# A change to a kernel

A Trainium2 kernel in raw Bass. Each change is traced through the code before it is run; then its result is given, and at the end why.

## The inputs

From the reference program:

~~~python
D_MODEL = 1024
BATCH = 1
SEQ = 1024
DEPTH = 2
DEC_BATCH = 1
DEC_SEQ = 32
PAST_LEN = 128
CHUNK = 64
N_EVEN = (DEPTH + 1) // 2
N_ODD = DEPTH // 2
PLE_DIM = 256
NORM_EPS = 1e-6
NEG_INF = -1e30
CONV_W = 4
A_WIDTH = D_MODEL // 2
A_BLOCKS = 8
A_BLK = A_WIDTH // A_BLOCKS
RG_C = 8.0
B_HEADS = 8
B_KV_HEADS = 2
B_HEAD_DIM = 64
B_GROUPS = B_HEADS // B_KV_HEADS
B_Q = B_HEADS * B_HEAD_DIM
B_KV = B_KV_HEADS * B_HEAD_DIM
WINDOW = 128
WIN_CHUNKS = WINDOW // CHUNK
L0_IN = 2 * A_WIDTH + B_Q + 2 * B_KV
L0_MIX = A_WIDTH + B_Q
C_WIDTH = D_MODEL
C_HEADS = 4
C_HEAD_DIM = C_WIDTH // C_HEADS
C_QK_BLK = 4
L1_IN = 3 * C_WIDTH + 2 * C_HEADS
D_FF = ((8 * D_MODEL + 3 * 256 - 1) // (3 * 256)) * 256
kernel_name = 'hybrid_streaming_rglru_swa_mlstm_step'
~~~

The reference program's inputs, by name, type and shape:

~~~text
x_prompt: float32 [1, 1024, 1024]
x_sample: float32 [1, 32, 1024]
cache_a_conv: float32 [1, 1, 3, 512]
state_a_h: float32 [1, 1, 512]
cache_b_k: float32 [1, 1, 128, 2, 64]
cache_b_v: float32 [1, 1, 128, 2, 64]
cache_c_conv: float32 [1, 1, 3, 1024]
state_c_C: float32 [1, 1, 4, 256, 256]
state_c_n: float32 [1, 1, 4, 256]
state_c_m: float32 [1, 1, 4]
p_prompt: float32 [2, 1, 1024, 256]
p_sample: float32 [2, 1, 32, 256]
norm_mix_g: float32 [2, 1024]
norm_ffn_g: float32 [2, 1024]
final_g: float32 [1024]
ab_w_in: float32 [1, 1024, 1792]
ab_conv_w: float32 [1, 4, 512]
ab_conv_b: float32 [1, 512]
ab_w_r: float32 [1, 8, 64, 64]
ab_b_r: float32 [1, 512]
ab_w_i: float32 [1, 8, 64, 64]
ab_b_i: float32 [1, 512]
ab_lambda: float32 [1, 512]
ab_sinks: float32 [1, 8]
ab_w_out: float32 [1, 1024, 1024]
c_w_in: float32 [1, 1024, 3080]
c_b_gate: float32 [1, 8]
c_conv_w: float32 [1, 4, 1024]
c_conv_b: float32 [1, 1024]
c_w_q: float32 [1, 256, 4, 4]
c_w_k: float32 [1, 256, 4, 4]
c_norm_g: float32 [1, 1024]
c_w_out: float32 [1, 1024, 1024]
ffn_w_in: float32 [2, 1024, 5632]
ffn_w_out: float32 [2, 2816, 1024]
ple_w_proj: float32 [2, 256, 1024]
ple_w_gate: float32 [2, 1024, 1024]
~~~

## The kernel

This version passes the check below. Parts that the changes do not touch are left out, as marked.

~~~python
from contextlib import ExitStack
import numpy as np
import concourse.bass as bass
from concourse import mybir
F32 = mybir.dt.float32
F32R = mybir.dt.float32r
ALU = mybir.AluOpType
ACT = mybir.ActivationFunctionType
AX = mybir.AxisListType
ds = bass.ds
P = 128
D = 1024
KT = D // P
TP, TS = 1024, 32
TOK = TP + TS
NT = 3
TW = TOK // NT
# ... lines 18 to 22 left out
CA = UA - 3
SA = TP + 3
HD = 64
SLOTS = 11
NQ = 9
CH = 9
H = 4
HC = 256
UC = 3 + TP + 3 + P
CC = UC - 3
F_TILES = 22
FCH = F_TILES // 2
SLOPE = [2.0 ** -(h + 1) for h in range(8)]
# ... lines 36 to 44 left out
B1_OUT = B1_VO + 16
# ... lines 46 to 48 left out
NW = 4
# ... lines 50 to 57 left out
NVEC = (_at + 7) // 8 * 8
# ... lines 59 to 61 left out
        self.eng, self.sem, self.n = eng, sem, 0
    def mark(self, ins):
        ins.then_inc(self.sem, 1)
        self.n += 1
# ... lines 66 to 70 left out
def build(nc, I, O):
    with ExitStack() as ctx:
# ... lines 73 to 75 left out
        def sem(name):
            return ctx.enter_context(nc.semaphore(name))
# ... lines 78 to 108 left out
        ident = at("ident", o_vecs + NVEC + 128, [P, P])
# ... lines 110 to 138 left out
        uu = at("uu", o_x, [P, KT, UC])
        c = o_x + KT * UC
        cbd = at("cbd", c, [P, 2, KT, P])
# ... lines 142 to 145 left out
        cmask = at("cmask", c + 3892, [P, P])
        stage = at("stage", c + 4020, [P, 2, 2 * P])
        cq = at("cq", c + 4532, [P, KT, P])
        ck = at("ck", c + 5556, [P, KT, P])
        vb = at("vb", c + 6580, [P, H, HC + 1])
        ob = at("ob", c + 7608, [P, H, HC])
        cs = at("cs", c + 8632, [P, H, 2, HC + 1])
        kw = at("kw", c + 10688, [P, KT, P])
        dw = at("dw", c + 11712, [P, H, P])
        sw = at("sw", c + 12224, [P, H, P])
        hb = at("hb", c + 12736, [P, H, HC])
# ... lines 157 to 159 left out
        iq = at("iq", m + 14784, [P, H, HC + 1])
        st = at("st", m + 14576, [P, 128])
        rsmall = at("rsmall", m + 14576 + 128, [4, 64])
        ps = ctx.enter_context(nc.psum_tensor("ps", [P, 8, 512], F32))
        def bank(b, n=TW):
            return ps[:, b, 0:n]
# ... lines 166 to 198 left out
        c_sent = sem("c_sent")
# ... lines 200 to 211 left out
        dve_step = sem("dve_step")
# ... lines 213 to 263 left out
        dwm_ready = sem("dwm_ready")
# ... lines 265 to 269 left out
        num_done = sem("num_done")
        iq_ready = sem("iq_ready")
        num_read = sem("num_read")
        cup_done = sem("cup_done")
        cup_read = sem("cup_read")
        var_ready = sem("var_ready")
        sd_ready = sem("sd_ready")
        hb_ready = sem("hb_ready")
        htr_done = sem("htr_done")
        ch_ready = sem("ch_ready")
        cl_ready = sem("cl_ready")
# ... lines 281 to 292 stand in the diff
        by_tile = [(j, tt) for tt in range(NT) for j in range(4)]
        last_half = [(j, tt) for tt in range(NT) for j in range(4, 8)]
        TAIL = {"out0": by_tile + last_half}
        for name in ("gate0", "gate1"):
# ... lines 297 to 314 left out
        def in0_read(p):
            return FREE0["in0"] + max(u for u, (q, _) in enumerate(IN0) if q == p) + 1
# ... lines 317 to 320 left out
        def q_filled(n):
            last = (q_cols(n)[0] + q_cols(n)[1] - 1) // TW
# ... lines 323 to 348 left out
        def _(sp):
            for p, b in enumerate((0, 1, 2, 3, 4, 5, 10, 11, 12, 13, 6, 7, 8, 9)):
                sp.wait_ge(raw_free, p + 1)
                sp.dma_start(raw[:, p % NRAW, :], I["wstream"][b]).then_inc(raw_landed[p % NRAW], 16)
                if p == 3:
                    sp.dma_start(ua[:, :, 3 + TP:6 + TP], I["a_conv"]).then_inc(m0_in, 16)
                    sp.dma_start(lbd[:, :, :, :], I["lbd"]).then_inc(m0_in, 16)
                    sp.dma_start(ident[:, :], I["ident"]).then_inc(m0_in, 16)
                    sp.dma_start(kt[:, 9 * P:10 * P], I["kc"]).then_inc(m0_in, 16)
                    sp.dma_start(vtok[:, 9, :], I["vc"]).then_inc(m0_in, 16)
            for i in range(B_IN0 // NRAW, NBLK // NRAW):
                for j in range(NRAW):
                    sp.wait_ge(raw_free, NRAW * i + j + 1)
                    sp.dma_start(raw[:, j, :], I["wstream"][NRAW * i + j]).then_inc(raw_landed[j], 16)
            for tt in range(NT):
                sl = slice(tt * TW, (tt + 1) * TW)
                for k in range(0, KT, 4):
                    sp.wait_ge(xt_ready, 1 + KT * tt + k + 4)
                    sp.dma_start(O["yT"][:, k:k + 4, sl], ybuf[:, k:k + 4, sl]).then_inc(y_sent, 16)
            sp.wait_ge(y_sent, 16 * NT * 2)
        @block.gpsimd
        def _(pool):
            pool.memset(seeds[:, 0:1], 0.0).then_inc(raw_free, NRAW)
            pool.memset(seeds[:, 1:2], 0.0).then_inc(block_done, NW)
# ... lines 373 to 375 left out
            for j, s_ in enumerate((rt_ready, rstd_ready, ss_done, xt_ready, xl_ready, cl_ready, num_read, cup_read,
                                    hb_ready, htr_done, ple_added)):
                pool.memset(seeds[:, 8 + j:9 + j], 0.0).then_inc(s_, 1)
            for j in range(2):
                pool.memset(seeds[:, 20 + j:21 + j], 0.0).then_inc(stage_out[j], 16)
            pool.memset(seeds[:, 6:7], 0.0).then_inc(zero_ready, 1)
            zero = seeds[:, 6:7].to_broadcast([P, KT * P])
# ... lines 383 to 389 stand in the diff
                if b in later:
                    pool.wait_ge(xl_ready, 1 + later[b])
                if b == 6:
                    pool.wait_ge(uc_ready, 1)
# ... lines 394 to 403 left out
        def done_count(b):
            return b + 1 + NW
        @block.tensor
        def _(pe):
            def norm_sum(ni, tt):
                if ni == 0:
                    pe.wait_ge(in_added, added_at(tt))
                    src = sqsum_i
                else:
                    pe.wait_ge(sq_added, sums_at(ni, 12 + 4 * tt + 3))
                    src = tail_sums(ni)[0]
# ... lines 415 to 417 left out
            def tail_phase(phase, b0, ni, xl_at=None, last_chunk=None):
                for u, (j, tt) in enumerate(TAIL[phase]):
                    if u < SKIP[phase]:
                        continue
                    if last_chunk is not None and u == 2:
                        pe.wait_ge(cl_ready, 1 + 2 * (CH - 1))
                        transpose_h(last_chunk)
                    if last_chunk is not None and u == 4:
                        pe.wait_ge(cl_ready, 1 + 2 * CH)
                    pe.wait_ge(raw_free, split_count(b0 + j))
                    pe.wait_ge(acc_free, tail_free(phase, u) - 6)
                    slot = (b0 + j) % NW
                    for k in range(KT):
                        if xl_at is not None and j == 0:
                            pe.wait_ge(xl_ready, 1 + xl_at + KT * tt + k + 1)
                        mm = hilo(pe, bank(tail_bank(phase, u)), wh[:, slot, k, :], wl[:, slot, k, :],
                                  xh[:, k, tt * TW:(tt + 1) * TW], xl[:, k, tt * TW:(tt + 1) * TW],
                                  k == 0, k == KT - 1)
                    mm.then_inc(acc_done if tt < NT - 1 else block_done, 1)
# ... lines 437 to 439 left out
            def dense(slot, b, free, bank0, xl_at=None):
                pe.wait_ge(raw_free, split_count(b))
                for tt in range(NT):
                    pe.wait_ge(acc_free, free + tt + 1)
                    for k in range(KT):
                        if xl_at is not None:
                            pe.wait_ge(xl_ready, 1 + xl_at + KT * tt + k + 1)
                        mm = hilo(pe, bank((bank0 + tt) % 6), wh[:, slot, k, :], wl[:, slot, k, :],
                                  xh[:, k, tt * TW:(tt + 1) * TW], xl[:, k, tt * TW:(tt + 1) * TW],
                                  k == 0, k == KT - 1)
                    mm.then_inc(acc_done if tt < NT - 1 else block_done, 1)
# ... lines 451 to 464 left out
            def transpose_v():
                pe.wait_ge(acc_free, in0_read(5))
                pe.wait_ge(gate_out, 18)
                for j in range(9):
# ... lines 469 to 471 left out
                    mm = pe.transpose(ps[0:n, 6 + j // 4 % 2, (j % 4) * P:(j % 4 + 1) * P], vt[:, j * P:j * P + n], ident[:, :])
                    if j in (3, 7, 8):
                        mm.then_inc(vtr_done, 1)
            def unit(b, tt, out):
                pe.wait_ge(raw_free, split_count(b))
                slot = b % NW
                for k in range(KT):
                    mm = hilo(pe, out, wh[:, slot, k, :], wl[:, slot, k, :],
# ... lines 480 to 495 left out
            def scores(n):
# ... lines 497 to 502 left out
                for g in range(4):
                    for kvh in range(2):
                        half = slice(kvh * HD, (kvh + 1) * HD)
                        mm = pe.matmul(ps[0:w, 2 * kvh + g // 2, (g % 2) * 256:(g % 2) * 256 + 256],
# ... lines 507 to 509 left out
            def transpose_p(h):
# ... lines 511 to 516 left out
                for g in range(4):
                    for kk in range(2):
                        j = 2 * g + kk
                        mm = pe.transpose(ps[:, 4 + j // 4, (j % 4) * P:(j % 4) * P + w],
                                          ss[0:w, h % 2, g, kk * P:(kk + 1) * P], ident[0:w, 0:w])
                mm.then_inc(pt_done, 1)
            def outputs(n):
# ... lines 524 to 530 left out
                for kk in range(2):
                    for kvh in range(2):
                        half = slice(kvh * HD, (kvh + 1) * HD)
                        mm = pe.matmul(ps[half, 6, :].rearrange("p (g t) -> p g t", g=4)[:, :, 0:w],
# ... lines 535 to 557 left out
            def ffn(layer, b0):
                xl_at = XLN[f"ffn{layer}"]
                c0 = FCH * layer
                def up(cx, b, slot0, first=False):
                    for f in range(2):
                        pe.wait_ge(raw_free, split_count(b + 2 * f + 1))
                        for tt in range(NT):
                            pair = 6 * cx + 3 * f + tt
                            if first and f == 0:
                                out = f"out{layer}"
                                last = max(u for u in range(18, 24) if tail_bank(out, u) in (2 * tt, 2 * tt + 1))
# ... lines 569 to 575 left out
                            for w in range(2):
                                slot = (slot0 + 2 * f + w) % NW
                                for k in range(KT):
                                    if first and f == 0 and w == 0:
                                        pe.wait_ge(xl_ready, 1 + xl_at + KT * tt + k + 1)
                                    mm = hilo(pe, bank(2 * tt + w), wh[:, slot, k, :], wl[:, slot, k, :],
# ... lines 582 to 587 left out
                def down(cx, b, slot0, par, pairs):
                    pe.wait_ge(hl_ready, 6 * (cx + 1))
                    for u in range(24):
# ... lines 591 to 597 left out
                        for kk in range(2):
                            wk = (mo % 4) * 2 + kk
                            mm = hilo(pe, bank(u % 8), wh[:, slot, wk, :], wl[:, slot, wk, :],
# ... lines 601 to 613 left out
            def ple(layer, b0):
                pe.wait_ge(pl_ready, 2 * (layer + 1))
                pe.wait_ge(raw_free, split_count(b0 + 1))
                for tt in range(NT):
                    for mo in range(KT):
# ... lines 619 to 623 left out
                        for kk in range(2):
                            wk = (mo % 4) * 2 + kk
                            mm = hilo(pe, bank((u + OFF[f"proj{layer}"]) % 6), wh[:, slot, wk, :], wl[:, slot, wk, :],
                                      ph[:, kk, tt * TW:(tt + 1) * TW], pl[:, kk, tt * TW:(tt + 1) * TW],
                                      kk == 0, kk == 1)
                        if u < 23:
                            mm.then_inc(acc_done, 1)
                        else:
                            mm.then_inc(block_done, 2)
                tail_phase(f"gate{layer}", b0 + 2, 2 + 2 * layer, XLN[f"ple{layer}"])
            pe.wait_ge(const_in, 16)
            for u, (p, tt) in enumerate(IN0):
# ... lines 636 to 638 left out
                for k in range(KT):
                    if p == 0:
                        pe.wait_ge(xl_ready, 1 + XLN["mix0"] + KT * tt + k + 1)
                    mm = hilo(pe, bank((OFF["in0"] + u) % 6), wh[:, slot, k, :], wl[:, slot, k, :],
                              xh[:, k, tt * TW:(tt + 1) * TW], xl[:, k, tt * TW:(tt + 1) * TW],
                              k == 0, k == KT - 1)
                mm.then_inc(acc_done if tt < NT - 1 else block_done, 1)
# ... lines 646 to 665 left out
            def rows_to_columns():
# ... lines 667 to 673 left out
                for h in range(H):
                    mm = pe.matmul(ps[:, 6, 256 + CH * h:256 + CH * (h + 1)], sel[:, h, :], rsmall[:, 32:32 + CH],
                                   start=True, stop=True)
                for cc in range(CH):
                    n = P if cc < CH - 1 else TS
                    mm = pe.transpose(ps[0:n, 6, 320 + 4 * cc:324 + 4 * cc], rstd[0:4, cc * P:cc * P + n], ident[0:4, 0:4])
                mm.then_inc(cols_done, 1)
            for half in range(2):
                for i in range(0, 2):
                    for pr in range(2):
                        slot = (2 * pr + B1_VO) % NW
                        pair = 4 * half + 2 * i + pr
                        b = B1_VO + 2 * pair
                        pe.wait_ge(raw_free, split_count(b + 1))
                        for j in range(CH):
# ... lines 689 to 692 left out
                            for k in range(KT):
                                mh = xh_flat[:, k * TOK + j * P:k * TOK + (j + 1) * P]
                                ml = xl_flat[:, k * TOK + j * P:k * TOK + (j + 1) * P]
                                out = ps[:, (u + OFF["vo1"]) % 6, 0:2 * P]
                                mm = hilo(pe, out, mh, ml, wh[:, slot:slot + 2, k, :], wl[:, slot:slot + 2, k, :],
                                          k == 0, k == KT - 1)
                            if j < CH - 1:
                                mm.then_inc(acc_done, 1)
                            else:
# ... lines 702 to 724 stand in the diff
                pe.wait_ge(hb_ready, 1 + 4 * n + 4)
                for t in range(KT):
                    mm = pe.transpose(ps[:, 6 + t // 4, (t % 4) * P:(t % 4 + 1) * P],
                                      hb[:, t // 2, (t % 2) * P:(t % 2 + 1) * P], ident[:, :])
                mm.then_inc(htr_done, 1)
            def chunk(n, last):
                def across(h):
# ... lines 732 to 746 stand in the diff
                    across(0)
                    across(1)
                pe.wait_ge(v_in, 16 * (n + 1))
                pe.wait_ge(sw_ready, n + 1)
                within(0)
                within(1)
                for h in (2, 3):
                    if n != 1:
                        across(h)
# ... lines 756 to 767 stand in the diff
            pe.wait_ge(cols_out, 2)
            pe.wait_ge(c_zero, 1)
            front(0)
            chunk(0, None)
            for i in range(1, CH):
                front(i)
                chunk(i, i - 1)
            pe.wait_ge(cl_ready, 1 + 2 * (CH - 2))
            pe.wait_ge(num_read, 1 + 4 * CH)
            pe.wait_ge(cup_read, 1 + 8 * CH)
            tail_phase("out1", B1_OUT, 3, last_chunk=CH - 1)
# ... lines 779 to 782 left out
        def _(dve):
# ... lines 784 to 788 left out
            def low(ni, tt, k):
                sl = slice(tt * TW, (tt + 1) * TW)
# ... lines 791 to 848 left out
            def tail_unit_wait(phase, b0, u):
# ... lines 850 to 852 left out
                else:
                    dve.wait_ge(block_done, done_count(b0 + j))
            def out_phase(phase, b0, ni, layer):
                def add(u):
                    j, tt = TAIL[phase][u]
                    tail_unit_wait(phase, b0, u)
                    xs = x[:, j, tt * TW:(tt + 1) * TW]
                    dve.tensor_tensor(xs, bank(tail_bank(phase, u)), xs, ALU.add).then_inc(acc_free, 1)
# ... lines 861 to 867 left out
            def ffn(layer):
                c0 = FCH * layer
# ... lines 870 to 915 left out
                b0 = (B0_FFN, B1_FFN)[layer]
# ... lines 917 to 1110 left out
            def out_low(n):
                col, w = q_cols(n)
                dve.wait_ge(oh_ready, n + 1)
                ov = ps[:, 6, :].rearrange("p (g t) -> p g t", g=4)[:, :, 0:w]
                dve.tensor_tensor(xl[:, 4:8, col:col + w], ov, xh[:, 4:8, col:col + w].bitcast(F32),
                                  ALU.subtract).then_inc(mix_low, 1)
# ... lines 1117 to 1179 left out
            dve.memset(uu[:, :, 0:3], 0.0).then_inc(pads_ready, 1)
            dve.memset(uu[:, :, 6 + TOK:UC], 0.0).then_inc(pads_ready, 1)
# ... lines 1182 to 1232 left out
            for i in range(0, KT // 2):
                for j in range(2):
# ... lines 1235 to 1237 left out
                    def uv(o):
                        return uu[:, ds(n, 1), o:o + CC].rearrange("p a t -> p (a t)")
                    def cvec(name, o):
                        return vecs[:, ds(VEC[name] + o + n, 1)]
                    step.mark(dve.tensor_tensor(uu[:, n, 3:3 + TP], uu[:, n, 3:3 + TP], rstd[:, 0:TP], ALU.mult))
                    step(dve.tensor_tensor(uu[:, n, 6 + TP:6 + TOK], uu[:, n, 6 + TP:6 + TOK], rstd[:, TP:TOK],
                                           ALU.mult))
                    step(dve.tensor_scalar(cv, uv(0), cvec("c_w", 0), cvec("c_b", 0), ALU.mult, ALU.add))
                    for o in range(1, 4):
                        ins = dve.scalar_tensor_tensor(cv, uv(o), cvec("c_w", 8 * o), cv, ALU.mult, ALU.add)
                        if o < 3:
                            step(ins)
                        else:
                            ins.then_inc(ct_ready, 1)
# ... lines 1252 to 1263 stand in the diff
                dve.tensor_tensor(sw[:, :, :].rearrange("p h t -> p (h t)"), ps[:, 5, :],
                                  dw[:, :, :].rearrange("p h t -> p (h t)"), ALU.mult).then_inc(sw_ready, 1)
            def out_low(n):
                col, width = chunk_cols(n)
                for t in range(KT):
                    if t % 4 == 0:
                        dve.wait_ge(ch_ready, 2 * n + t // 4 + 1)
                    ins = dve.scalar_tensor_tensor(xl[:, t, ds(col, width)],
                                                   ps[:, 6 + t // 4, (t % 4) * P:(t % 4) * P + width], vec("c_g", t),
                                                   xh[:, t, ds(col, width)].bitcast(F32), ALU.mult, ALU.subtract)
                    if t % 4 < 3:
                        step.mark(ins)
                    else:
                        ins.then_inc(cl_ready, 1)
# ... lines 1278 to 1286 stand in the diff
                                             ALU.mult, ALU.add).then_inc(cup_read, 1)
            def normalise(h):
                dve.tensor_scalar(hb[:, h, :], hb[:, h, :], st[:, 24 + 2 * h:25 + 2 * h], st[:, 44 + h:45 + h],
                                  ALU.subtract, ALU.mult).then_inc(hb_ready, 1)
            def normalised(n):
                dve.wait_ge(sd_ready, n + 1)
                step(dve.reciprocal(st[:, 44:48], st[:, 40:44]))
            def chunk(n, last, nxt):
# ... lines 1295 to 1304 stand in the diff
                if last is not None:
                    normalised(last)
                    normalise(0)
                numerator(2)
                if last is not None:
                    for h in range(1, H):
                        normalise(h)
                numerator(3)
                dve.wait_ge(num_read, 1 + 4 * n + 4)
                step(dve.scalar_tensor_tensor(st[:, 32:36], iq[:, :, HC], -1.0, iq[:, :, HC], ALU.mult, ALU.max))
                step(dve.tensor_tensor(st[:, 32:36], st[:, 32:36],
                                       cols[:, ds(TAKEN[n], 1), 2, :].rearrange("p a h -> p (a h)"), ALU.max))
# ... lines 1317 to 1352 stand in the diff
                chunk(i, i - 1, i + 1)
            chunk(CH - 1, CH - 2, None)
            normalised(CH - 1)
            for h in range(H):
                normalise(h)
            out_low(CH - 1)
            dve.wait_ge(x_in, 16 * 3)
            out_phase("out1", B1_OUT, 3, 1)
# ... lines 1361 to 1363 left out
        def _(act):
            def squares(tt):
                act.wait_ge(xt_in[tt], 16)
                act.wait_ge(ss_done, 1 + tt)
                sl = slice(tt * TW, (tt + 1) * TW)
                for k in range(KT):
                    act.activation(sqx[:, (KT * tt + k) % 12, :], x[:, k, sl], ACT.Square).then_inc(sq_ready, 1)
            def root(ni, tt):
# ... lines 1372 to 1374 left out
                act.activation(rt[:, :], bank(6 + tt % 2), ACT.Sqrt, bias=vec("eps"), scale=1.0 / D).then_inc(rt_ready, 1)
            def high(ni, tt, k):
                gname = ("g_mix0", "g_ffn0", "g_mix1", "g_ffn1")[ni]
                sl = slice(tt * TW, (tt + 1) * TW)
                act.activation(xh[:, k, sl], x[:, k, sl], ACT.Copy, scale=vec(gname, k)).then_inc(xh_ready, 1)
# ... lines 1380 to 1386 left out
            def weight_high(b):
                act.wait_ge(raw_landed[b % NRAW], 16 * (b // NRAW + 1))
                act.wait_ge(block_done, b + 1)
                act.activation(wh[:, b % NW, :, :].rearrange("p k c -> p (k c)"), raw[:, b % NRAW, :],
                               ACT.Copy).then_inc(high_made, 1)
            def input_norm():
# ... lines 1393 to 1411 left out
                act.dma_start(dist[:, :, :], I["dist"]).then_inc(dist_in, 16)
# ... lines 1413 to 1450 left out
            def ffn(layer):
                c0 = FCH * layer
# ... lines 1453 to 1466 left out
                b0 = (B0_FFN, B1_FFN)[layer]
# ... lines 1468 to 1576 left out
            def exps(h):
# ... lines 1578 to 1580 left out
                for g in range(4):
                    ins = act.activation(ss[0:w, kvh, g, :], ss[0:w, kvh, g, :], ACT.Exp, bias=sm[0:w, kvh, 1, g:g + 1],
                                         scale=0.125, accum_out=sm[0:w, kvh, 4, g:g + 1])
                ins.then_inc(exp_done, 1)
            def copy_p(h):
# ... lines 1586 to 1589 left out
                src = ps[:, 4:6, :].rearrange("p b q -> p (b q)")
                if w == P:
                    act.activation(pts[:, h % 2, :, :].rearrange("p a q -> p (a q)"), src, ACT.Copy).then_inc(pt_out, 1)
                else:
                    act.activation(pts[:, h % 2, :, 0:w], src.rearrange("p (a q) -> p a q", q=P)[:, :, 0:w],
                                   ACT.Copy).then_inc(pt_out, 1)
            def out_high(n):
                col, w = q_cols(n)
                act.wait_ge(ot_done, n + 1)
                src = ps[:, 6, :].rearrange("p (g t) -> p g t", g=4)[:, :, 0:w]
                dst = xh[:, 4:8, col:col + w] if n in LOW_O else qt0[:, :, col:col + w]
                act.activation(dst, src, ACT.Copy).then_inc(oh_ready, 1)
            def y_high(tt):
                sl = slice(tt * TW, (tt + 1) * TW)
                act.activation(xh[:, 0:4, sl], ga[:, :, sl], ACT.Copy).then_inc(yh_ready, 1)
            exps(0)
            exps(1)
            for n in range(NQ):
                copy_p(2 * n)
                copy_p(2 * n + 1)
                if n == 3:
                    act.wait_ge(mix_low, LOW_Y[2])
                    act.dma_start(x[:, 0:4, :], I["xT"][:, 0:4, :]).then_inc(x_in, 16)
                    act.wait_ge(oh_ready, 3)
                    act.activation(xh[:, 4:8, 0:3 * P], qt0[:, :, 0:3 * P], ACT.Copy).then_inc(yh_ready, 1)
                if n == NQ - 1:
                    act.wait_ge(s_done, 2 * NQ)
                    act.wait_ge(mix_low, LOW_O012)
                    act.dma_start(x[:, 4:8, :], I["xT"][:, 4:8, :]).then_inc(x_in, 16)
# ... lines 1619 to 1630 left out
            act.dma_start(praw[:, :, :], I["pT"][0]).then_inc(p_in, 16)
# ... lines 1632 to 1634 left out
            act.dma_start(cbd[:, :, :, :], I["cbd"]).then_inc(c_in, 16)
            act.dma_start(sel[:, :, :], I["sel"]).then_inc(c_in, 16)
            act.dma_start(cmask[:, :], I["cmask"]).then_inc(c_in, 16)
            act.wait_ge(x_saved, 16)
            act.wait_ge(xl_ready, 1 + XLN["mix1"] + KT * NT)
            act.dma_start(uu[:, :, 3 + TP:6 + TP], I["c_conv"]).then_inc(c_in, 16)
            act.wait_ge(c_in, 64)
            act.wait_ge(pads_ready, 3)
            def u_out(n, j):
                for tt in range(NT):
                    unit_wait(tt, DONE0["u1"] + 2 * n + tt + 1, B1_U + n)
                    src = bank((OFF["u1"] + 3 * j + tt) % 6)
                    dst = uu[:, ds(n, 1), :].rearrange("p a t -> p (a t)")
                    if tt < NT - 1:
                        act.activation(dst[:, 3 + tt * TW:3 + (tt + 1) * TW], src, ACT.Copy).then_inc(acc_free, 1)
                    else:
                        act.activation(dst[:, 3 + tt * TW:3 + TP], src[:, 0:LAST], ACT.Copy)
                        act.activation(dst[:, 6 + TP:6 + TOK], src[:, LAST:TW], ACT.Copy).then_inc(acc_free, 1)
            def row_exps():
                act.wait_ge(rows_log, 1)
                act.activation(rsmall[:, 60:62], rows[:, 3, TP - 1:TOK:TS], ACT.Copy).then_inc(m_kept, 1)
                act.wait_ge(m_kept, 1)
                act.dma_start(arowd, arow[:, :]).then_inc(arow_sent, 16)
                act.dma_start(O["m_o"], rsmall[:, 60:62]).then_inc(m_sent, 16)
# ... lines 1659 to 1664 left out
            for i in range(0, KT // NW):
                for j in range(NW):
                    u_out(NW * i + j, j)
            act.wait_ge(acc_free, FREE0["u1"] + 24)
            act.activation(seeds[:, 5:6], seeds[:, 0:1], ACT.Copy).then_inc(block_done, 1)
            row_exps()
            act.wait_ge(cols_done, 1)
            act.activation(cols[:, :, :, :].rearrange("p c q h -> p (c q h)"), ps[:, 6, 0:CH * 4 * H],
                           ACT.Copy).then_inc(cols_out, 1)
            act.activation(decay[:, :, :].rearrange("p c h -> p h c"),
                           ps[:, 6, 256:256 + CH * H].rearrange("p (h c) -> p h c", h=H), ACT.Copy).then_inc(cols_out, 1)
            by_token = ps[:, 6, 320:320 + 4 * CH].rearrange("p (c q) -> p c q", q=4)
# ... lines 1677 to 1683 stand in the diff
                act.wait_ge(ct_ready, n + 1)
                act.activation(uu[:, ds(n, 1), 0:CC].rearrange("p a t -> p (a t)"), ct[j][:, :],
                               ACT.Silu).then_inc(silu_done, 1)
            def vo_out(pair, pr, it, func, j):
                u = CH * pr + j
# ... lines 1689 to 1693 left out
                act.activation(stage[:, u % 2, :], ps[:, (u + OFF["vo1"]) % 6, 0:2 * P], func,
                               scale=rcol[:, j:j + 1]).then_inc(acc_free, 1)
                act.wait_ge(acc_free, FREE0["vo1"] + CH * pair + j + 1)
                act.dma_start(vod[j, :, ds(pair * 2 * P, 2 * P)], stage[:, u % 2, :]).then_inc(stage_out[u % 2], 16)
            for half, func in ((0, ACT.Copy), (1, ACT.Sigmoid)):
                for i in range(0, 2):
                    for pr in range(2):
                        for j in range(CH):
                            vo_out(4 * half + 2 * i + pr, pr, 2 * half + i, func, j)
                            if half == 0 and j in (3, 7):
                                silu(4 * i + 2 * pr + j // 4, j // 4)
            def load_v(n):
                act.dma_start(vb[:, :, 0:HC], vod[TAKEN[n], :, 0:D].rearrange("p (h e) -> p h e", h=H)).then_inc(v_in, 16)
            def load_decays(n):
                act.wait_ge(sw_ready, n)
                act.dma_start(dw[:, :, :], arowd[:, TAKEN[n] * P:(TAKEN[n] + 1) * P].partition_broadcast(P)).then_inc(ab_in, 16)
# ... lines 1710 to 1716 stand in the diff
                                   ACT.Copy, scale=sc).then_inc(qk_out, 1)
            def powers(n):
                act.wait_ge(dwm_ready, n + 1)
                for h in range(H):
                    ins = act.activation(dw[:, h, :], dw[:, h, :], ACT.Exp,
                                         bias=cols[:, ds(TAKEN[n], 1), 0, h:h + 1].rearrange("p a h -> p (a h)"))
                ins.then_inc(dw_ready, 1)
# ... lines 1724 to 1730 stand in the diff
                act.wait_ge(htr_done, 1 + n + 1)
                for t in range(KT):
                    ins = act.activation(xh[:, t, ds(col, width)], ps[:, 6 + t // 4, (t % 4) * P:(t % 4) * P + width],
                                         ACT.Copy, scale=vec("c_g", t))
                    if t % 4 == 3:
                        ins.then_inc(ch_ready, 1)
            def deviation(n):
                act.wait_ge(var_ready, 4 * n + 4)
                act.activation(st[:, 40:44], st[:, 25:32:2], ACT.Sqrt, bias=vec("eps")).then_inc(sd_ready, 1)
            def chunk(n, last, nxt):
                act.wait_ge(cup_read, 1 + 8 * n)
# ... lines 1742 to 1751 stand in the diff
                    out_high(last)
                if nxt is not None:
# ... lines 1754 to 1763 stand in the diff
                act.wait_ge(stage_out[j], 16 + 16 * CH * 4)
            act.wait_ge(c_zero, 1)
            load_v(0)
            load_o(0)
            act.wait_ge(arow_sent, 16)
# ... lines 1769 to 1774 left out
                chunk(i, i - 1, i + 1)
            act.wait_ge(qk_done, 2 * CH)
            act.dma_start(x[:, :, :], xsave).then_inc(x_in, 16)
            chunk(CH - 1, CH - 2, None)
# ... lines 1779 to 1787 stand in the diff
            ple(1, B1_PLE)
            for s_, n_ in ((aconv_sent, 16), (kv_sent, 48), (ah_sent, 16), (cconv_sent, 16), (m_sent, 16)):
                act.wait_ge(s_, n_)
def tiles(v):
# ... lines 1792 to 1805 left out
_OUT = {"yT": (P, KT, TOK), "a_conv_o": (P, AT, 6), "a_h_o": (P, 2, AT), "k_o": (P, P + TS), "v_o": (P, P + TS),
        "c_conv_o": (P, KT, 6), "c_o": (2, P, H, 2, HC + 1), "m_o": (H, 2)}
def kernel(x_prompt, x_sample, cache_a_conv, state_a_h, cache_b_k, cache_b_v, cache_c_conv, state_c_C, state_c_n,
# ... lines 1809 to 1877 left out
    c0 = np.asarray(state_c_C[0, 0]).reshape(H, 2, P, HC).transpose(2, 0, 1, 3)
# ... lines 1879 to 1891 left out
    ins = {n: nc.dram_tensor(n, v.shape, F32, kind="ExternalInput").ap() for n, v in a.items()}
# ... lines 1893 to 1909 left out
~~~

## The check

Each version is built for the chip and then run in the instruction-level simulator with its race detector on. The run must end, and the outputs must be finite and agree with the reference within bounds. A version can fail by a data race, a semaphore race, a deadlock, NaN or inf, wrong values, a read of memory that it has not written, or a refusal by the build. The simulator fills memory that was never written with NaN and refuses most reads of bytes that still belong to an earlier tile.

## Change 1, to the kernel above

~~~diff
--- before.py
+++ after.py
@@ -281,12 +281,18 @@
         c_zero = sem("c_zero")
         c0_in = sem("c0_in")
         across_done = sem("across_done")
+        ob_read = sem("ob_read")
         arow_sent = sem("arow_sent")
         ab_in = sem("ab_in")
         block = ctx.enter_context(nc.Block())
         TAKEN = [CH - 1] + list(range(CH - 1))
         def chunk_cols(i):
             return (TP, TS) if i == 0 else (TAKEN[i] * P, P)
+        def half_tile(a, half, f):
+            return a[64 * half:64 * half + 64, :, f, :]
+        def state_half(a, half, f):
+            at_p = 64 * (half ^ f)
+            return a[at_p:at_p + 64, :, half, :]
         def across_count(i, h):
             return 4 * (i - (i > 1)) + h + 1
         by_block = [(j, tt) for j in range(4) for tt in range(NT)]
@@ -383,7 +389,17 @@
             pool.wait_ge(zero_ready, 1)
             later = {B0_FFN + 2: XLN["ffn0"] + KT * NT, B1_FFN + 2: XLN["ffn1"] + KT * NT,
                      B1_GATE + 1: XLN["mix1"] + KT * 2, B1_GATE + 2: XLN["mix1"] + KT * NT}
+            def mask(n):
+                pool.wait_ge(ab_in, 16 * (n + 1))
+                pool.tensor_tensor(dw[:, :, :], dw[:, :, :],
+                                   cmask[:, :].rearrange("p (o t) -> p o t", o=1).to_broadcast([P, H, P]),
+                                   ALU.add).then_inc(dwm_ready, 1)
             for b in range(NBLK):
+                if b == B1_OUT + 2:
+                    mask(0)
+                if b == B1_OUT + NW:
+                    for n in range(1, CH):
+                        mask(n)
                 j, r = b % NW, b % NRAW
                 pool.wait_ge(raw_landed[r], 16 * (b // NRAW + 1))
                 pool.wait_ge(block_done, b + 1)
@@ -702,23 +718,31 @@
                                 mm.then_inc(block_done, 2)
             def front(n):
                 ucol = TP + 3 if n == 0 else TAKEN[n] * P
-                pe.wait_ge(num_read, 1 + 4 * n)
-                for w, b0 in ((1, 2), (0, 6)):
-                    for t in range(KT):
-                        if w == 0 and n >= 2 and t % 4 == 0:
-                            pe.wait_ge(cl_ready, 1 + 2 * (n - 2) + t // 4 + 1)
-                        mm = pe.matmul(ps[:, b0 + t // 4, (t % 4) * P:(t % 4 + 1) * P], cbd[:, w, t, :],
-                                       uu[:, t, ds(ucol, P)], start=True, stop=True)
+                if n >= 1:
+                    pe.wait_ge(cup_read, 1 + 8 * n - 2)
+                def project(w, b0):
+                    for h in range(H):
+                        cols_h = slice(h * P, (h + 1) * P)
+                        for half in range(2):
+                            rows_h = slice(64 * half, 64 * half + 64)
+                            for f in range(2):
+                                at_p = 64 * (half ^ f)
+                                mm = pe.matmul(ps[at_p:at_p + 64, b0 + half, cols_h], cbd[rows_h, w, 2 * h + f, rows_h],
+                                               uu[rows_h, 2 * h + f, ds(ucol, P)], start=True, stop=True)
                     mm.then_inc(qk_done, 1)
+                project(1, 2)
                 pe.wait_ge(cup_read, 1 + 8 * n)
+                project(0, 0)
                 pe.wait_ge(qk_out, 2 * n + 1)
                 for t in range(KT):
-                    mm = pe.transpose(ps[:, t // 4, (t % 4) * P:(t % 4 + 1) * P], ck[:, t, :], ident[:, :])
+                    mm = pe.transpose(ps[:, 2 + t // 4, (t % 4) * P:(t % 4 + 1) * P], ck[:, 4 * (t % 2) + t // 2, :],
+                                      ident[:, :])
                 mm.then_inc(ktr_done, 1)
                 pe.wait_ge(qk_out, 2 * n + 2)
+                pe.wait_ge(num_read, 1 + 4 * n)
                 for h in range(H):
                     for dk in range(2):
-                        mm = pe.matmul(ps[:, 5, h * P:(h + 1) * P], ck[:, 2 * h + dk, :], cq[:, 2 * h + dk, :],
+                        mm = pe.matmul(ps[:, 5, h * P:(h + 1) * P], ck[:, 4 * dk + h, :], cq[:, 4 * dk + h, :],
                                        start=(dk == 0), stop=(dk == 1))
                 mm.then_inc(st_done, 1)
             def transpose_h(n):
@@ -732,15 +756,15 @@
                     if h >= 2:
                         pe.wait_ge(iq_ready, across_count(n, h - 2))
                     for dk in range(2):
-                        mm = pe.matmul(bank((7, 3)[h % 2], HC + 1), cq[:, 2 * h + dk, :], cs[:, h, dk, :],
+                        mm = pe.matmul(bank((4, 0)[h % 2], HC + 1), cq[:, 4 * dk + h, :], cs[:, h, dk, :],
                                        start=(dk == 0), stop=(dk == 1))
                     mm.then_inc(across_done, 1)
                 def within(h):
                     if h >= 2:
                         pe.wait_ge(num_read, 1 + 4 * n + h - 1)
-                    pe.matmul(bank((6, 2)[h % 2], HC + 1), sw[:, h, :], vb[:, h, :], start=True, stop=True).then_inc(num_done, 1)
+                    pe.matmul(bank((1, 5)[h % 2], HC + 1), sw[:, h, :], vb[:, h, :], start=True, stop=True).then_inc(num_done, 1)
                 if n == 0:
-                    pe.wait_ge(c0_in, 16)
+                    pe.wait_ge(c0_in, 16 * 4)
                 else:
                     pe.wait_ge(cup_read, 1 + 8 * n)
                 if n != 1:
@@ -756,12 +780,16 @@
                     within(h)
                 pe.wait_ge(kw_ready, 4 * n + 4)
                 for u in range(8):
-                    if u == 2 and last is not None:
+                    if u == 2:
+                        if last is not None:
+                            pe.wait_ge(cl_ready, 1 + 2 * last)
+                            transpose_h(last)
+                        if n != 1:
+                            pe.wait_ge(iq_ready, across_count(n, 3))
                         pe.wait_ge(num_read, 1 + 4 * n + 3)
-                        transpose_h(last)
                     if u >= 4:
                         pe.wait_ge(cup_read, 1 + 8 * n + u - 3)
-                    pe.matmul(bank((0, 1, 4, 5)[u % 4], HC + 1), kw[:, u, :], vb[:, u // 2, :],
+                    pe.matmul(bank((2, 3, 0, 1)[u % 4], HC + 1), kw[:, u, :], vb[:, u // 2, :],
                               start=True, stop=True).then_inc(cup_done, 1)
             pe.wait_ge(acc_free, FREE0["vo1"] + 72)
             pe.wait_ge(silu_done, KT + 2)
@@ -1252,12 +1280,7 @@
             dve.wait_ge(silu_done, KT + 2)
             dve.memset(vb[:, :, HC:HC + 1], 1.0).then_inc(c_zero, 1)
             dve.wait_ge(c_zero, 1)
-            dve.wait_ge(c0_in, 16)
-            def decays(n):
-                dve.wait_ge(ab_in, 16 * (n + 1))
-                dve.tensor_tensor(dw[:, :, :], dw[:, :, :],
-                                  cmask[:, :].rearrange("p (o t) -> p o t", o=1).to_broadcast([P, H, P]),
-                                  ALU.add).then_inc(dwm_ready, 1)
+            dve.wait_ge(c0_in, 16 * 4)
             def weigh(n):
                 dve.wait_ge(dw_ready, n + 1)
                 dve.wait_ge(st_done, n + 1)
@@ -1278,9 +1301,9 @@
             def update(n, u):
                 dve.wait_ge(cup_done, 8 * n + u + 1)
                 csv = cs[:, u // 2, u % 2, :]
-                src = bank((0, 1, 4, 5)[u % 4], HC + 1)
+                src = bank((2, 3, 0, 1)[u % 4], HC + 1)
                 if n == 1:
-                    dve.wait_ge(c_sent, 16)
+                    dve.wait_ge(c_sent, 16 * 4)
                     dve.tensor_copy(csv, src).then_inc(cup_read, 1)
                 else:
                     dve.scalar_tensor_tensor(csv, csv, decay_col(TAKEN[n], u // 2), src,
@@ -1295,10 +1318,10 @@
                 def numerator(h):
                     dve.wait_ge(num_done, 4 * n + h + 1)
                     if n == 1:
-                        dve.tensor_copy(iq[:, h, :], bank((6, 2)[h % 2], HC + 1)).then_inc(num_read, 1)
+                        dve.tensor_copy(iq[:, h, :], bank((1, 5)[h % 2], HC + 1)).then_inc(num_read, 1)
                     else:
                         dve.wait_ge(iq_ready, across_count(n, h))
-                        dve.tensor_tensor(iq[:, h, :], bank((6, 2)[h % 2], HC + 1), iq[:, h, :],
+                        dve.tensor_tensor(iq[:, h, :], bank((1, 5)[h % 2], HC + 1), iq[:, h, :],
                                           ALU.add).then_inc(num_read, 1)
                 numerator(0)
                 numerator(1)
@@ -1317,36 +1340,32 @@
                 step(dve.reciprocal(st[:, 36:40], st[:, 32:36]))
                 for u in range(4):
                     update(n, u)
+                for u in range(4, 8):
+                    update(n, u)
+                if nxt is not None and last is not None:
+                    out_low(last)
                 dve.wait_ge(o_in, 16 * (n + 1))
                 dve.wait_ge(htr_done, 1 + n)
                 for h in range(H):
-                    step.mark(dve.scalar_tensor_tensor(hb[:, h, :], iq[:, h, 0:HC], st[:, 36 + h:37 + h],
-                                                       ob[:, h, :], ALU.mult, ALU.mult))
-                if nxt is None:
-                    for u in range(4, 8):
-                        update(n, u)
-                else:
-                    update(n, 4)
-                    update(n, 5)
-                    if last is not None:
-                        out_low(last)
-                    update(n, 6)
-                    update(n, 7)
+                    ins = dve.scalar_tensor_tensor(hb[:, h, :], iq[:, h, 0:HC], st[:, 36 + h:37 + h],
+                                                   ob[:, h, :], ALU.mult, ALU.mult)
+                    if h < H - 1:
+                        step.mark(ins)
+                    else:
+                        ins.then_inc(ob_read, 1)
+                dve.wait_ge(ob_read, n + 1)
                 step.wait()
+                if nxt is not None:
+                    weigh(nxt)
                 for h in range(H):
                     step.mark(dve.bn_stats(st[:, 6 * h:6 * h + 6], hb[:, h, :]))
                 step.wait()
-                if nxt is not None:
-                    decays(nxt)
                 for h in range(H):
                     dve.bn_aggr(st[:, 24 + 2 * h:26 + 2 * h], st[:, 6 * h:6 * h + 6]).then_inc(var_ready, 1)
-                if nxt is not None:
-                    weigh(nxt)
-                elif last is not None:
+                if nxt is None and last is not None:
                     out_low(last)
             def decay_col(n, h):
                 return decay[:, ds(n, 1), h:h + 1].rearrange("p a h -> p (a h)")
-            decays(0)
             weigh(0)
             chunk(0, None, 1)
             for i in range(1, CH - 1):
@@ -1677,7 +1696,9 @@
             act.activation(rcol[:, 0:CH - 1], by_token[:, 0:CH - 1, 0], ACT.Copy).then_inc(cols_out, 1)
             act.activation(rcol[0:TS, CH - 1:CH], by_token[0:TS, CH - 1, 0:1], ACT.Copy).then_inc(cols_out, 1)
             act.wait_ge(cols_out, 4)
-            act.dma_start(cs[:, :, :, :], I["c0"]).then_inc(c0_in, 16)
+            for half in range(2):
+                for f in range(2):
+                    act.dma_start(state_half(cs, half, f), half_tile(I["c0"], half, f)).then_inc(c0_in, 16)
             act.wait_ge(ctail_ready, 2)
             act.dma_start(O["c_conv_o"], ctail[:, :, :, :].rearrange("p t a j -> p t (a j)")).then_inc(cconv_sent, 16)
             def silu(n, j):
@@ -1710,7 +1731,7 @@
             def load_o(n):
                 act.dma_start(ob[:, :, :], vod[TAKEN[n], :, D:2 * D].rearrange("p (h e) -> p h e", h=H)).then_inc(o_in, 16)
             def keys_queries(n):
-                for w, (dst, sc, b0) in enumerate(((ck, HC ** -0.5, 2), (cq, 1.0, 6))):
+                for w, (dst, sc, b0) in enumerate(((ck, HC ** -0.5, 2), (cq, 1.0, 0))):
                     act.wait_ge(qk_done, 2 * n + w + 1)
                     act.activation(dst[:, :, :].rearrange("p a t -> p (a t)"),
                                    ps[:, b0:b0 + 2, :].rearrange("p b t -> p (b t)"),
@@ -1724,7 +1745,7 @@
                 act.wait_ge(ktr_done, n + 1)
                 for h in range(H):
                     act.activation(kw[:, 2 * h:2 * h + 2, :].rearrange("p a d -> p (a d)"),
-                                   ps[:, h // 2, (h % 2) * HC:(h % 2) * HC + HC], ACT.Copy,
+                                   ps[:, 2 + h // 2, (h % 2) * HC:(h % 2) * HC + HC], ACT.Copy,
                                    scale=cols[:, ds(TAKEN[n], 1), 3, h:h + 1].rearrange("p a h -> p (a h)")).then_inc(kw_ready, 1)
             def out_high(n):
                 col, width = chunk_cols(n)
@@ -1742,10 +1763,12 @@
                 for h in range(H):
                     if n != 1:
                         act.wait_ge(across_done, across_count(n, h))
-                        act.activation(iq[:, h, :], bank((7, 3)[h % 2], HC + 1), ACT.Copy,
+                        act.activation(iq[:, h, :], bank((4, 0)[h % 2], HC + 1), ACT.Copy,
                                        scale=cols[:, ds(TAKEN[n], 1), 1, h:h + 1].rearrange("p a h -> p (a h)")).then_inc(iq_ready, 1)
                     if h == 1 and last is not None:
                         deviation(last)
+                        act.wait_ge(ob_read, n)
+                        load_o(n)
                     if h == 1 and nxt is not None:
                         load_decays(nxt)
                 if last is not None:
@@ -1754,10 +1777,11 @@
                     act.wait_ge(cup_done, 8 * n + 8)
                     load_v(nxt)
                     keys_queries(nxt)
-                    act.wait_ge(cup_read, 1 + 8 * n + 8)
-                    load_o(nxt)
                     if n == 0:
-                        act.dma_start(O["c_o"][1], cs[:, :, :, :]).then_inc(c_sent, 16)
+                        act.wait_ge(cup_read, 1 + 8 * n + 8)
+                        for half in range(2):
+                            for f in range(2):
+                                act.dma_start(half_tile(O["c_o"][1], half, f), state_half(cs, half, f)).then_inc(c_sent, 16)
                     act.activation(seeds[:, 7:8], seeds[:, 0:1], ACT.Exp)
                     powers(nxt)
             for j in range(2):
@@ -1779,9 +1803,11 @@
             deviation(CH - 1)
             out_high(CH - 1)
             act.wait_ge(cup_read, 1 + 8 * CH)
-            act.dma_start(O["c_o"][0], cs[:, :, :, :]).then_inc(c_sent, 16)
+            for half in range(2):
+                for f in range(2):
+                    act.dma_start(half_tile(O["c_o"][0], half, f), state_half(cs, half, f)).then_inc(c_sent, 16)
             act.wait_ge(cl_ready, 1 + 2 * CH)
-            act.wait_ge(c_sent, 32)
+            act.wait_ge(c_sent, 16 * 8)
             act.dma_start(praw[:, :, :], I["pT"][1]).then_inc(p_in, 16)
             out_phase("out1", 3, 1)
             ffn(1)
~~~

### Trace

1. Hunks in order.
 - Semaphore `ob_read`; helpers `half_tile` and `state_half`.
 - Pool: `mask(n)` adds `cmask` to `dw`, at blocks `B1_OUT+2` and `B1_OUT+NW`.
 - PE `front`: 64x64 projections, k to banks 2,3 and q to banks 0,1; transposes to banks 2,3; scores in bank 5.
 - PE `chunk`: across in banks 4/0, within in 1/5, updates in 2,3,0,1; `transpose_h` behind a `cl_ready` wait.
 - DVE: `decays` removed; bank indices; `c0_in` and `c_sent` counts; updates 4..7 and `out_low` moved before the `hb` products; `weigh(nxt)` before `bn_stats`.
 - ACT: four DMAs for each state copy; bank indices; `load_o(n)` moved into h==1 behind `ob_read`; the `cup_read` wait at the chunk's end kept only for n==0.

2. Layout. `project` writes partitions `64*(half^f)`, bank `b0+half`, columns `h`. The flat copy gives `ck[:, 4*half+h, :]`. half=0,f=1 lands at partition 64; half=1,f=1 at 0. `state_half` puts c0 rows `64*half`, feature f, at partition `64*(half^f)`, index `half`: the same map. Scores use `4*dk+h` on both operands. Transpose t=2h+dk reads `ck[:, 4*(t%2)+t//2]`, so `kw[:, u]` updates `cs[:, u//2, u%2]`. Values agree. The input halves are separable only if `cbd` has no block crossing row 64; `C_QK_BLK = 4` gives that.

3. Do two row tiles write one bank? Row tile `half` writes only bank `b0+half`, so the row-tile collision of the Trainium skill's "PSUM — Partial Sum Buffer" page does not arise. Each product is a single `start=True` matmul that accumulates nothing, so cleared bits do no harm.

4. PSUM reuse.
 - k projection of n: `cup_read >= 8n-1` means u=5 of n-1 has been read; banks 2,3 are last used by u=4,5. q projection: `1+8n` covers u=6,7 in banks 0,1.
 - Transposes into 2,3 follow `qk_out 2n+1`. Scores in bank 5 follow `num_read 1+4n`, so within(3) has been read.
 - within(1) in bank 5 follows `sw_ready`. u=0,1 follow `kw_ready 4n+4`. u=2,3 follow `iq_ready` for h=3 and `num_read 1+4n+3`, covering banks 0 and 1. u>=4 waits for the read of u-4.
 - Banks 6,7: `cl_ready 1+2*last` covers `out_low(last-1)`; for last=0 it is 1, the seed.
 These close.

5. State DMAs. `c0_in` is 4*16=64 at both waits. `c_sent` is 64 before the n=1 update and 128 at the end, each the full total in flight, so no partial count is used.

6. Pool mask. `mask(0)` waits `ab_in` 16, `mask(n)` 16(n+1). `load_decays(nxt)` waits `sw_ready` n+1, so `weigh(n)` has finished with `dw`. `powers` waits `dwm_ready`. `cmask` landed before ACT passed `c_in` 64, ahead of the decay DMA. GpSimd touches only SBUF. The call that loads decays for chunk 0 is left out.

7. Could the new order deadlock? DVE chunk n: `out_low(n-1)` needs `ch_ready`, from ACT `out_high(n-1)`, from `transpose_h(n-1)` at u==2, which needs `normalise(3)`, issued earlier on DVE. `weigh(n+1)` needs `powers(n+1)`, which needs front(n+1), which needs `cup_read` and `num_read`, both earlier. `deviation(n)` sits in ACT chunk n+1, after `powers(n+1)`, so no cycle appears.

8. `ob`: `load_o(n)` waits `ob_read >= n`, raised by the last `hb` product of chunk n-1; DVE waits `o_in 16*(n+1)`. Chunk 1: `ob_read` 1, then `o_in` 32. Ordered.

9. `iq`: DVE reads `iq[:, h, 0:HC]` in the `hb` products of chunk n; ACT rewrites `iq[:, h, :]` in chunk n+1. What orders the write after the read? Before the change the products stood before updates 4..7, so ACT's opening `act.wait_ge(cup_read, 1 + 8 * n)` implied them. Now all eight updates precede the products, with `out_low(last)`, `o_in` and `htr_done` between. Take n=1, then chunk 2:
 - DVE chunk 1: updates 0..7 raise `cup_read` to 17, then `out_low(0)`, then the products read `iq`, then `ob_read` = 2.
 - ACT chunk 2 opens with `cup_read >= 17`, met before the products. h=0 waits `across_done >= across_count(2,0)` = 4*(2-1)+0+1 = 5, then writes `iq[:, 0, :]`.

10. Might `across_done` 5 carry the order through PE? front(2) waits `cup_read` 15 and 17, `qk_out` 5 and 6, `num_read` 9. chunk(2) waits `cup_read` 17, then issues across(0) and across(1), which have no `iq_ready` wait for h<2. `sw_ready >= 3`, from `weigh(2)` after the products, is waited only after those two. `qk_out` comes from `keys_queries(2)`, behind `cup_done` 16 and `qk_done`. None follows the products.

11. Might ACT's own stream carry it? In chunk 1 it waits `ob_read >= 1` (products of chunk 0), `sw_ready` 2 (`weigh(1)`), `htr_done` 2 and `cup_done` 16. `powers(2)` waits `dwm_ready` 3, now from Pool, whose `mask(2)` waits only `ab_in` 48, and `ktr_done` from front(2). Formerly `dwm_ready` came from DVE after the products; that link went too. In chunk 2 the `ob_read >= 2` wait stands inside h==1, after the writes of `iq[:, 0, :]` and `iq[:, 1, :]`. Heads 2 and 3 are covered, heads 0 and 1 are not. Chunk 1 escapes because `n != 1` skips its ACT write; a middle trip such as chunk 5 and the last, chunk 8, repeat the gap.

12. Other moves. `weigh(nxt)` overwrites `sw` after within(3) was read through `num_done`. `hb` is overwritten after `htr_done` 1+n. The `iq[:, :, HC]` denominators are read before the updates, so they remain ordered. `deviation` reads `st` after `var_ready`.

13. Weighing: layout, banks, DMA counts and progress close. The unordered ACT write of `iq` heads 0 and 1 against the DVE `hb` reads of the previous chunk does not. A race detector that follows semaphores should meet it first at chunk 2. If the DVE in practice finishes early the values could still be right, but the ordering is absent on every schedule. The forecast is a data race in SBUF.

Verdict before the run: it fails with a data race (chance of passing: 6 in 100).

### Result

The version failed with a data race.

~~~text
RaceCondition: Single-core race (core 0)
WRITE(iq_122) without proper synchronization with prior op READ(iq_122) which is DVE instruction #1281, but this WRITE is only synchronized with DVE instructions through #1272.
Prior Instruction I-22992 : DVE TensorScalarPtr wait:S[htr_done]>=2 out=[dt.float32@hb_118_set:[[1024, 128], [1, 256]]] in=[dt.float32@iq_122_set:[[1028, 128], [1, 256]], dt.float32@st_123_set+36:[[128, 128], [1, 1]], dt.float32@ob_113_set:[[1024, 128], [1, 256]]] op0=AluOpType.mult reverse0=False op1=AluOpType.mult reverse1=False apply_transpose=False is_tensor_scalar_addr=False is_scalar_tensor_tensor=True is_tensor_tensor_scan=False negate_second_output=False  update:S[dve_step]++1
Current Instruction I-26965 : ACT Activation wait:S[across_done]>=5 out=[dt.float32@iq_122_set:[[1028, 128], [1, 257]]] in=[dt.float32@ps_set+2048:[[4096, 128], [1, 257]], 0, dt.float32@cols_106_set+20:[[144, 128], [1, 1]], 0] func=ActivationFunctionType.Copy  update:S[iq_ready]++1
~~~

## Trying a fix

Steps 9 to 11 found it. I-22992 (DVE #1281) is chunk 1's first `hb` product. I-26965 is ACT's `iq[:, 0, :]` write behind `across_done` 5, ordered only through #1272, likely update 7. ACT must wait for `ob_read` >= n before head 0.

~~~diff
--- before.py
+++ after.py
@@ -1761,4 +1761,5 @@
             def chunk(n, last, nxt):
                 act.wait_ge(cup_read, 1 + 8 * n)
+                act.wait_ge(ob_read, n)
                 for h in range(H):
                     if n != 1:
~~~

The last `hb` product of chunk n-1 raises `ob_read` to n, so every `iq` write of ACT chunk n now follows all four reads. That product needs `o_in` 16n, `htr_done` n and ACT's `ch_ready`, all supplied before ACT enters chunk n, so no cycle forms. The wait at n=0 is trivially met. A second fault in later chunks or left-out lines remains the chief risk, though the printed bank, `ob` and `dw` orders close. Chance of passing: 87 in 100.

The patched version passed the check.

The pass confirms in the simulator that ACT's new opening wait orders every `iq` write after the previous chunk's products; the patched version was not run on a chip. It cures the fault. Heads 0 and 1 give up their overlap with those products, and the later `ob_read` wait is now redundant. "ACT must wait" is too strong: PE could wait for `ob_read` before `across(0)` instead.

## Why change 1 failed

The deciding rule is in the Trainium skill's "Trainium Architecture — The Big Picture": engines run in parallel and only semaphores order them. Before the change the products stood ahead of updates 4 to 7, so ACT's `cup_read` wait covered them, and `decays(nxt)` on DVE gave a second link. A chip would be exposed too (not run).

The trace in hindsight. The verdict before the run was right. Steps 9 to 11 decided it, and they hold. Step 6 left the caller of the chunk 0 decay load open as left out; the patched version's pass supports its count in the simulator. That pass also agrees with steps 2, 4, 5, 7 and 8 on layout, bank reuse, DMA totals, progress and `ob`: the patch adds one wait at the head of ACT's chunk and leaves all other lines alone. It proves nothing about the chip. The trace named no second fault, and none showed.

To carry over. When reads are moved behind the increments that used to imply them, recheck every other engine's wait on that semaphore, and see that the replacement wait precedes the first overwrite for every head, not only the later ones.
